# A change to a kernel

A Trainium2 kernel in raw Bass for eight cores. Each change is traced through the code before it is run; then its result is given, and at the end why.

## The inputs

From the reference program:

~~~python
D_MODEL = 1024
BATCH = 16
SEQ = 256
DEPTH = 4
DEC_BATCH = 4
DEC_SEQ = 1024
PAST_LEN = 256
GRID_W = 64
Q_BLOCK = 128
HA = 4
DA = 64
HB = 8
KVB = 2
DB = 64
HC = 8
DC = 64
NA_ROWS = 8
NA_COLS = 16
D_FF = 4 * D_MODEL
N_BRANCH = 3
ROPE_BASE = 10000.0
EPS = 1e-6
NEG = -1e30
QA = 2 * HA * DA
KA = 2 * HA * DA
VA = HA * 2 * DA
QB = HB * DB
KB = KVB * DB
VB = KVB * DB
QC = HC * DC
KC = HC * DC
VC = HC * DC
D_IN = QA + KA + VA + QB + KB + VB + QC + KC + VC + N_BRANCH * D_MODEL
SPLIT_IDX = (QA, QA + KA, QA + KA + VA, QA + KA + VA + QB, QA + KA + VA + QB + KB,
             QA + KA + VA + QB + KB + VB, QA + KA + VA + QB + KB + VB + QC,
             QA + KA + VA + QB + KB + VB + QC + KC, QA + KA + VA + QB + KB + VB + QC + KC + VC)
OUT_A = HA * 2 * DA
OUT_B = HB * DB
OUT_C = HC * DC
def setup_inputs(seed: int = 0) -> dict:
    key = jax.random.key(seed)
    ks = jax.random.split(key, 32)
    f32 = jnp.float32
    def nrm(k, shape, scale):
        return jax.random.normal(k, shape, f32) * scale
    L = PAST_LEN
    return {
        "x_prompt": nrm(ks[0], (BATCH, SEQ, D_MODEL), 1.0),
        "x_sample": nrm(ks[1], (DEC_BATCH, DEC_SEQ, D_MODEL), 1.0),
        "c": nrm(ks[2], (DEC_BATCH, D_MODEL), 1.0),
        "cache_a_k": nrm(ks[3], (DEC_BATCH, DEPTH, L, 2 * HA, DA), 1.0),
        "cache_a_v": nrm(ks[4], (DEC_BATCH, DEPTH, L, HA, 2 * DA), 1.0),
        "cache_b_k": nrm(ks[5], (DEC_BATCH, DEPTH, L, KVB, DB), 1.0),
        "cache_b_v": nrm(ks[6], (DEC_BATCH, DEPTH, L, KVB, DB), 1.0),
        "cache_c_k": nrm(ks[7], (DEC_BATCH, DEPTH, L, HC, DC), 1.0),
        "cache_c_v": nrm(ks[8], (DEC_BATCH, DEPTH, L, HC, DC), 1.0),
        "c_ctx": nrm(ks[9], (D_MODEL,), 1.0),
        "w_mod": nrm(ks[10], (DEPTH, D_MODEL, 6 * D_MODEL), D_MODEL ** -0.5),
        "b_mod": nrm(ks[11], (DEPTH, 6 * D_MODEL), 0.02),
        "g_norm1": 1.0 + nrm(ks[12], (DEPTH, D_MODEL), 0.1),
        "g_norm2": 1.0 + nrm(ks[13], (DEPTH, D_MODEL), 0.1),
        "w_in": nrm(ks[14], (DEPTH, D_MODEL, D_IN), D_MODEL ** -0.5),
        "b_gate": nrm(ks[15], (DEPTH, N_BRANCH * D_MODEL), 0.02),
        "lambda_qk": nrm(ks[16], (DEPTH, 4, DA), 0.1),
        "g_subln": 1.0 + nrm(ks[17], (DEPTH, 2 * DA), 0.1),
        "g_qnorm": 1.0 + nrm(ks[18], (DEPTH, DB), 0.1),
        "g_knorm": 1.0 + nrm(ks[19], (DEPTH, DB), 0.1),
        "rel_bias": nrm(ks[20], (DEPTH, HC, 2 * NA_ROWS - 1, 2 * NA_COLS - 1), 0.1),
        "w_branch_a": nrm(ks[21], (DEPTH, OUT_A, D_MODEL), OUT_A ** -0.5),
        "w_branch_b": nrm(ks[22], (DEPTH, OUT_B, D_MODEL), OUT_B ** -0.5),
        "w_branch_c": nrm(ks[23], (DEPTH, OUT_C, D_MODEL), OUT_C ** -0.5),
        "w_out": nrm(ks[24], (DEPTH, D_MODEL, D_MODEL), D_MODEL ** -0.5),
        "w_ff1": nrm(ks[25], (DEPTH, D_MODEL, D_FF), D_MODEL ** -0.5),
        "w_ff2": nrm(ks[26], (DEPTH, D_FF, D_MODEL), D_FF ** -0.5),
        "g_final": 1.0 + nrm(ks[27], (D_MODEL,), 0.1),
    }
~~~

## The kernel

This version passes the check below. Parts that the changes do not touch are left out, as marked.

~~~python
import itertools
import math
from collections import namedtuple
from contextlib import ExitStack
import numpy as np
import concourse.bass as bass
import concourse.mybir as mybir
from concourse.bass_utils import run_bass_kernel_spmd
F32 = mybir.dt.float32
BF16 = mybir.dt.bfloat16
AF = mybir.ActivationFunctionType
ALU = mybir.AluOpType
# ... lines 13 to 22 left out
NSTG = 3
WSLOT = 4096
C_QA, C_KA, C_VA, C_QB, C_KB, C_VB, C_QC, C_KC, C_VC, C_G = 0, 512, 1024, 1536, 2048, 2176, 2304, 2816, 3328, 3840
_SM = {}
_off = 0
for _n, _w in (("cvec", 8), ("bmod", 4 * 48), ("gn1", 32), ("gn2", 32), ("gfin", 8), ("bgate", 4 * 24),
               ("gsub", 4), ("gq", 4), ("gk", 4), ("mb", 20)):
    _SM[_n] = (_off, _w)
    _off += _w
# ... lines 32 to 36 left out
EC_AT = {(0, 0): (0, 0), (0, 1): (640, 0), (1, 0): (0, 0), (1, 1): (896, 4)}
NP = 5
LAG = 3
CTXW = {"A": (0, 4, 512), "B": (512, 1, 128), "C": (640, 4, 512)}
# ... lines 41 to 44 left out
        self.sem = es.enter_context(nc.semaphore(name))
# ... lines 46 to 48 left out
    def done(self, *key):
        self.count += 1
        self.table[key] = self.count
        return 1
    def at(self, *key):
        return self.known[key] if self.known else 1
def proj_items():
    a = [("A", "v", t, 0) for t in range(4)]
    for i, (d, j) in enumerate((("k", 0), ("k", 2), ("q", 0), ("q", 2))):
        a += [("A", d, j, 0), ("A", d, j + 1, 0), ("A", "v", 4 + i, 0), ("B", "q", i, 0)]
    a += [("A", "k", 0, 1), ("A", "k", 1, 1), ("B", "q", 0, 1), ("A", "k", 2, 1), ("A", "k", 3, 1), ("B", "q", 1, 1),
          ("B", "k", 0, 0), ("A", "q", 0, 1), ("A", "q", 1, 1), ("B", "k", 0, 1), ("A", "q", 2, 1), ("A", "q", 3, 1),
          ("B", "q", 2, 1), ("B", "q", 3, 1), ("B", "v", 0, 0), ("B", "v", 1, 0)]
# ... lines 62 to 67 stand in the diff
OORD = [(c, h) for h in range(2) for c in range(8)]
FORD = [(j, h) for h in range(2) for j in range(8)] + [(j, h) for j in range(8, 32) for h in range(2)]
EORD = [(c, h) for c in range(4) for h in range(2)] + [(c, h) for h in range(2) for c in range(4, 8)]
XORD = [(k, h) for k in range(8) for h in range(2)]
def norm_order(l, w):
    return OORD if w else EORD if l else XORD
def merge_order():
    return [(c, h, br) for cg in range(4) for br in range(3) for c in (2 * cg, 2 * cg + 1) for h in range(2)]
def dense_order():
    out = []
    for l in range(DEPTH):
        out += [("P", l) + t for t in PROJ["AB"]]
# ... lines 80 to 86 left out
DENSE_NO = {n: i for i, n in enumerate(DENSE)}
def weight_blocks():
    out = []
    def mod(l, b):
        out.append((("mod", l, b), ("M", l, b)))
    for b in range(4):
        mod(0, b)
    for l in range(DEPTH):
        out.append((("v", l, "A"), ("P", l, "A", "v", 7, 0)))
        out.append((("k", l, "A"), ("P", l, "A", "k", 3, 1)))
        out.append((("q", l, "B"), ("P", l, "B", "q", 3, 1)))
        out.append((("q", l, "A"), ("P", l, "A", "q", 3, 1)))
        out.append((("kv", l, "B"), ("P", l, "B", "v", 1, 0)))
# ... lines 100 to 102 left out
        out.append((("k", l, "C"), ("P", l, "C", "k", 3, 1)))
        out.append((("q", l, "C"), ("P", l, "C", "q", 3, 1)))
        out.append((("v", l, "C"), ("P", l, "C", "v", 7, 0)))
        for cg in range(4):
            for br in range(3):
                out.append((("g", l, cg, br), ("B", l, 2 * cg + 1, 1, br)))
        for cb in range(2):
            out.append((("o", l, cb), ("O", l, cb * 4 + 3, 1)))
        for b in range(8):
            out.append((("f", l, b), ("F", l, 4 * b + 3, 1)))
# ... lines 113 to 116 left out
        for c in range(8):
            out.append((("e", l, c), ("E", l, c, 1)))
# ... lines 119 to 123 left out
WNO = {b: i for i, (b, _) in enumerate(WBLK)}
Step = namedtuple("Step", "mix j qp parts col first last g")
Step.__doc__ = """Scores of one tile of Q (two heads, a half of the partitions each) with keys: 512 columns a head.
parts: (key tile, first query of the half, queries, first column of the step) each; col: the exponential's
bias; g: number of the unit (a tile of Q and a half)."""
def attention_steps(mix):
# ... lines 130 to 134 left out
    for g, (j, qp) in enumerate(units):
# ... lines 136 to 139 left out
        for hq in range(2):
            qs = 2 * qp + hq
            for ks in sorted({kt // 2 for kt in C_KT[qs]}) if mix == "C" else own:
                todo.append((((2 * ks + 1, hq * 256, 256, 0), (2 * ks, hq * 256, 256, 256)), ks * 4 + qs))
        for i, (parts, col) in enumerate(todo):
            steps.append(Step(mix, j, qp, parts, col, i == 0, i == len(todo) - 1, g))
    return steps
STEPS = attention_steps("A") + attention_steps("B") + attention_steps("C")
# ... lines 148 to 159 stand in the diff
TILE_ENDS = {i: [t for t, k in f if k == 7] for i, f in FILL.items()}
MOD_AT = {10 * g + 6: 4 + g for g in range(8)}
def build(known):
    nc = bass.Bass("TRN2", target_bir_lowering=False)
    es = ExitStack()
    with es:
        def din(name, shape):
            return nc.dram_tensor(name, list(shape), F32, kind="ExternalInput").ap()
        def dout(name, shape):
            return nc.dram_tensor(name, list(shape), F32, kind="ExternalOutput").ap()
# ... lines 170 to 189 left out
        def sb(name, shape, dt):
            return es.enter_context(nc.sbuf_tensor(name, list(shape), dt))
# ... lines 192 to 213 left out
        stage = sb("stage", [128, NSTG, 512], F32)
        rcb = sb("rcb", [128, 512], F32)
        Onb = sb("onb", [128, 2, 512], F32)
        dfb = sb("dfb", [128, 2, 512], F32)
        ps = es.enter_context(nc.psum_tensor("psall", [128, 8, 512], F32))
        def tally(name):
            t = Tally(es, nc, name, known)
            tallies.append(t)
            names.append(name)
# ... lines 223 to 234 left out
        EVA = tally("act_evicted")
# ... lines 236 to 241 left out
        EVD = tally("dve_evicted")
        T2D = tally("rot_read")
        FIN = tally("dve_tile_done")
        XND = tally("xnorm_done")
        AND = tally("attn_dve")
# ... lines 247 to 251 left out
        ONE = tally("ones_done")
        def dsem(name):
            return es.enter_context(nc.semaphore(name))
        w_a = [dsem(f"weights_a{i}") for i in range(NSLOT)]
        s_sm, s_cos, s_sin, s_lq, s_perm, s_ident = [dsem(n) for n in ("ld_sm", "ld_cos", "ld_sin", "ld_lq", "ld_perm",
                                                                     "ld_ident")]
        s_x = [dsem(f"ld_x{k}") for k in range(8)]
# ... lines 259 to 265 stand in the diff
        def KT(mix, j, c0, c1):
            o = (KBOFF if mix == "B" else KOFF) + j * 1280
            return arena[:, o + c0:o + c1]
        def Vt(mix, kt, c0, c1):
            if mix == "C" and kt >= 8:
                return dfb[:, :, :].rearrange("p a b -> p (a b)").bitcast(BF16)[:, kt % 8 * 768 + c0:kt % 8 * 768 + c1]
            o = VOFF + kt * 512 if mix == "A" else VBOFF + kt * 192 if mix == "B" else VCOFF[kt]
            return arena[:, o + c0:o + c1]
        def Vpairs(mix, kt, n):
            v = Vt(mix, kt, 0, 1)
            return bass.AP(v.tensor, v.offset, [list(v.ap[0]), [192, n], [128, 2], [1, 64]])
        def Vones(mix, kt, n):
            v = Vt(mix, kt, 64, 65)
            return bass.AP(v.tensor, v.offset, [list(v.ap[0]), [192, n], [1, 64]])
        def ECt(g, c0, c1):
            t = tf[:, g % 2 * 3:g % 2 * 3 + 3, :].rearrange("p a b -> p (a b)").bitcast(BF16)
            return t[:, c0:c1]
        def OT(c, c0, c1):
            return arena[:, OOFF + c * 1024 + c0: OOFF + c * 1024 + c1]
        def YT(c, c0, c1):
            return arena[:, c * 1024 + c0: c * 1024 + c1]
        def smc(name, a, b=None):
            o, _ = _SM[name]
            return sm[:, o + a: o + (a + 1 if b is None else b)]
        def bank(name):
# ... lines 291 to 307 stand in the diff
            n = DENSE_NO[name] - 4
            if n < 0:
# ... lines 310 to 316 stand in the diff
        def wait_weights(pe, b):
            i = WNO[b]
            pe.wait_ge(w_a[i % NSLOT], 16 * (i // NSLOT + 1))
        def pe_mod(pe, l, b, bk=7):
            wait_weights(pe, ("mod", l, b))
            wv = wpart(("mod", l, b), 0, 8, 512)
            for jj in range(4):
                j = b * 4 + jj
                for k in range(8):
                    i = pe.matmul(ps[:, bk, j:j + 1], wv[:, k, jj * 128:(jj + 1) * 128], cs[:, k:k + 1], start=k == 0,
# ... lines 327 to 333 left out
        def pe_rotate(pe, l, t):
            r = ROPES.index(t)
            name = ("P", l) + t
            if t[0] == "B":
                bs = [x for x in ROPES if x[0] == "B"]
# ... lines 339 to 341 left out
                    pe.wait_ge(LND.sem, LND.at("P", l, *bs[b - 2]))
                pe.matmul(ps[:, 6 + b % 2, :], bones[:, :], sqb[:, b % 2, :], start=True, stop=True).then_inc(
                    AUX.sem, AUX.done("bn", *name))
            pe.wait_ge(TMP.sem, TMP.at(*name))
            if r >= 2:
                pe.wait_ge(T2D.sem, T2D.at("P", l, *ROPES[r - 2]))
            pe.matmul(ps[:, 4 + r % 2, :], permb[:, :], tmpb[:, r % 2, :], start=True, stop=True).then_inc(
                AUX.sem, AUX.done("pm", *name))
        def pe_proj(pe, l):
            seen = set()
            for i, t in enumerate(PROJ["AB"]):
# ... lines 353 to 360 left out
                if dst == "v" and mix == "A":
                    for k in range(8):
                        pe.wait_ge(HTD.sem, HTD.at(l, 0, k, j // 4))
                        mm = pe.matmul(bank(name), hT[:, k, j * 128:(j + 1) * 128], wv[:, k, :], start=k == 0,
                                       stop=k == 7)
                elif dst == "v":
                    for x in range(4):
                        for k in range(8):
                            mm = pe.matmul(bank(name)[:, x * 128:(x + 1) * 128],
                                           hT[:, k, (4 * j + x) * 128:(4 * j + x + 1) * 128], wv[:, k, 128:256],
                                           start=k == 0, stop=k == 7)
                else:
                    for k in range(8):
                        mm = pe.matmul(bank(name), wv[:, k, j * 128:(j + 1) * 128], hT[:, k, h * 512:(h + 1) * 512],
# ... lines 375 to 378 left out
                if i and PROJ["AB"][i - 1][1] != "v":
                    pe_rotate(pe, l, PROJ["AB"][i - 1])
        def c_bank(t):
            return ps[:, 6 + PROJ["C"].index(t) % 2, :]
        def pe_fill(pe, l, ip):
            for t, k in FILL.get(ip, []):
                _, dst, j, h = t
                b = (dst, l, "C")
                if k == 0:
                    wait_weights(pe, b)
                    i = PROJ["C"].index(t)
                    if i >= 2:
                        pe.wait_ge(EVD.sem, EVD.at("P", l, *PROJ["C"][i - 2]))
                    elif i:
                        pe.wait_ge(AND.sem, AND.at("s", l, "A", 7))
                    else:
                        pe.wait_ge(AND.sem, AND.at("o", l, "A", 6))
# ... lines 396 to 402 left out
                    mm.then_inc(MMD.sem, MMD.done("P", l, *t))
        def pe_scores(pe, l, ip):
            st = STEPS[ip]
            if ip >= 2:
                pe.wait_ge(EXP.sem, EXP.at(l, ip - 2))
            else:
                n = DENSE_NO[("P", l) + PROJ["AB"][-1]]
# ... lines 410 to 415 left out
            if cbias:
                k1, q0, _, _ = st.parts[0]
                c0, ub = EC_AT[(st.qp, q0 // 256)]
                u0 = c0 + (6 - 2 * k1 + 8 * st.qp - ub) * 64 + q0
                if (ip - C_FIRST) % 7 == 2:
                    pe.wait_ge(s_ec[st.g % 2], 16 * (4 * l + st.g // 2 + 1))
                for x in range(2):
                    t = ECt(st.g, x * 1536 + u0, x * 1536 + u0 + 128)
                    b = bass.AP(t.tensor, t.offset, [list(t.ap[0]), [128, 2], [1, 256]])
                    pe.matmul(ps[:, 2 * (ip % 2) + x, :], identb[:, :], b, start=True, stop=False)
            for kt, q0, n, o in st.parts:
                stop = not cbias or o + n == 512
                for x in range(2):
                    p = slice(64 * x, 64 * x + 64)
                    i = pe.matmul(ps[:, 2 * (ip % 2) + x, o:o + n],
# ... lines 431 to 434 left out
        def wait_values(pe, l, st):
            if st.mix == "A":
                if st.g >= 1:
                    pe.wait_ge(AND.sem, AND.at("c", l, st.g - 1))
                if st.g >= 2:
                    pe.wait_ge(AND.sem, AND.at("s" if st.g % 2 else "o", l, "A", st.g - 2))
            elif st.mix == "B":
                pe.wait_ge(AND.sem, AND.at("x", l, st.g - 1) if st.g else AND.at("c", l, 7))
            elif st.g >= 2:
                pe.wait_ge(AND.sem, AND.at("o", l, "C", st.g - 2))
            elif st.g == 1:
                for t in PROJ["C"][-2:]:
                    pe.wait_ge(EVD.sem, EVD.at("P", l, *t))
            else:
                pe.wait_ge(AND.sem, AND.at("x", l, 7))
        def vbank(st, x):
            return 4 + x + (2 * (st.g % 2) if st.mix == "C" else 0)
        def v_and_ones(st, kt, x):
            c = 64 * x + (192 * st.j if st.mix == "C" else 0)
            return Vt(st.mix, kt, c, c + 128)
        def pe_values(pe, l, ip):
            st = STEPS[ip]
            pe.wait_ge(EXP.sem, EXP.at(l, ip))
            if st.first:
                wait_values(pe, l, st)
            for kt, q0, n, o in st.parts:
                stop = st.last and o + n == 512
                for x in range(2):
                    h = 2 * (st.j % 2) + x
                    i = pe.matmul(ps[:, vbank(st, x), q0:q0 + n],
                                  Vt("A", kt, h * 128, h * 128 + 128) if st.mix == "A" else v_and_ones(st, kt, x),
                                  pring[:, ip % NP, x, o:o + n], start=st.first, stop=stop)
# ... lines 467 to 471 left out
            for kt, q0, n, o in st.parts:
                stop = st.last and o + n == 512
                for x in range(2):
                    i = pe.matmul(ps[64 * x:64 * x + 64, 6 + st.g % 2, q0:q0 + n], ones[:, 0:64],
                                  pring[:, ip % NP, x, o:o + n], start=st.first, stop=stop)
            i.then_inc(PVD.sem, PVD.done(l, ip))
        def pe_subln(pe, l, g):
            pe.wait_ge(SQD.sem, SQD.at("sub", l, g))
            for x in range(2):
                i = pe.matmul(ps[64 * x:64 * x + 64, 7, :], ones[:, 0:64], sqb[:, g // 2 % 2 * 2 + x, :], start=True,
                              stop=True)
            i.then_inc(AUX.sem, AUX.done("sub", l, g))
        def subln_due(ip, after):
            if 0 <= ip - after < B_FIRST and STEPS[ip - after].last and STEPS[ip - after].g % 2:
                return STEPS[ip - after].g
            return None
        def pe_attention(pe, l):
            for ip in range(N_STEPS + LAG):
                if ip == 0:
                    pe.wait_ge(FIN.sem, FIN.at("P", l, "A", "q", 3, 1))
                    pe.wait_ge(KRD.sem, KRD.at("P", l, "A", "k", 3, 1))
                    pe.wait_ge(s_ck["A"], 16 * (l + 1))
                elif ip == B_FIRST:
                    pe.wait_ge(FIN.sem, FIN.at("P", l, "B", "q", 3, 1))
                    pe.wait_ge(KRD.sem, KRD.at("P", l, "B", "k", 0, 1))
                    pe.wait_ge(s_ck["B"], 16 * (l + 1))
                elif ip == C_FIRST:
                    pe.wait_ge(CKD.sem, CKD.at("P", l, "C", "q", 3, 1))
                    pe.wait_ge(s_ck["C"], 16 * (l + 1))
                if ip < N_STEPS:
                    pe_scores(pe, l, ip)
                if ip == LAG:
                    pe.wait_ge(EVA.sem, EVA.at("P", l, "A", "v", 7, 0))
# ... lines 505 to 511 stand in the diff
                for m, first in (("A", 0), ("B", B_FIRST), ("C", C_FIRST)):
                    if ip == first + LAG:
                        for i in range(2):
                            pe.wait_ge(s_cv[m][i], 16 * (l + 1))
                pe_fill(pe, l, ip)
                for s in VALUES_AT.get(ip, []):
                    pe_values(pe, l, s)
                if subln_due(ip, 9) is not None:
                    pe_subln(pe, l, subln_due(ip, 9))
        def pe_merge(pe, l):
            for c, h, br in merge_order():
# ... lines 523 to 529 left out
                for k in range(8):
                    i = pe.matmul(bank(("G", l, c, h, br)), gv[:, k, cc * 128:(cc + 1) * 128],
# ... lines 532 to 534 left out
                if (c, h, br) == (0, 0, 2):
                    pe.wait_ge(AND.sem, AND.at("o", l, "C", 7))
                for k in range(4):
                    i = pe.matmul(bank(("B", l, c, h, br)), bv[:, k, cc * 128:(cc + 1) * 128],
                                  OT(br * 4 + k, h * 512, (h + 1) * 512), start=k == 0, stop=k == 3)
                i.then_inc(MMD.sem, MMD.done("B", l, c, h, br))
        def pe_wo(pe, l):
            for n, (c, h) in enumerate(OORD):
# ... lines 543 to 547 left out
                for k in range(8):
                    if c == 0:
                        pe.wait_ge(YRD.sem, YRD.at(l, k, h, 2))
                    i = pe.matmul(bank(("O", l, c, h)), wv[:, k, (c % 4) * 128:(c % 4 + 1) * 128],
# ... lines 552 to 555 left out
        def pe_ffn(pe, l):
            for n, (j, h) in enumerate(FORD):
# ... lines 558 to 563 left out
                for k in range(8):
                    if j == 0:
                        pe.wait_ge(HTD.sem, HTD.at(l, 1, k, h))
                    i = pe.matmul(bank(("F", l, j, h)), wv[:, k, jj * 128:(jj + 1) * 128],
# ... lines 568 to 575 left out
            for n, (c, h) in enumerate(EORD):
# ... lines 577 to 580 left out
                for j in range(32):
                    if c == 0:
                        pe.wait_ge(HRD.sem, HRD.at("F", l, j, h))
                    i = pe.matmul(bank(("E", l, c, h)), wv[:, j, :],
# ... lines 585 to 606 left out
        def act_square_x(act, l, w, n):
            k, h = norm_order(l, w)[n]
            if w == 1:
                act.wait_ge(EVD.sem, EVD.at("O", l, k, h))
            elif l:
                act.wait_ge(EVD.sem, EVD.at("E", l - 1, k, h))
            elif h == 0:
# ... lines 614 to 624 left out
            act.activation(out=r, in_=r, func=AF.Exp, scale=-0.5).then_inc(RSD.sem, RSD.done("N", l, w, h))
        def act_h(act, l, w, k, h):
            par = l % 2
            if k == 0 and h == 0:
                act.wait_ge(MTD.sem, MTD.at(l, "a2" if w else "a1"))
            act.wait_ge(XND.sem, XND.at(l, w, k, h))
            act.activation(out=hT[:, k, h * 512:(h + 1) * 512], in_=tf[:, k % 4, :], func=AF.Identity,
# ... lines 632 to 641 stand in the diff
                    eng.wait_ge(KRD.sem, KRD.at("P", *prev))
        def act_tile(act, l, t):
            mix, dst, j, h = t
            name = ("P", l) + t
            act.wait_ge(MMD.sem, MMD.at(*name))
            if dst == "v":
# ... lines 648 to 656 stand in the diff
                bs = [x for x in ROPES if x[0] == "B"]
                b = bs.index(t)
                if b >= 2:
                    act.wait_ge(AUX.sem, AUX.at("bn", "P", l, *bs[b - 2]))
                act.activation(out=sqb[:, b % 2, :], in_=bank(name), func=AF.Square).then_inc(SQD.sem, SQD.done(*name))
            if r >= 2:
                act.wait_ge(AUX.sem, AUX.at("pm", "P", l, *ROPES[r - 2]))
            act.activation(out=tmpb[:, r % 2, :], in_=bank(name), func=AF.Identity,
                           scale=1.0 if mix == "A" else smc("gq" if dst == "q" else "gk", l)).then_inc(
                TMP.sem, TMP.done(*name))
        def act_tile_rstd(act, l, t):
            name = ("P", l) + t
            s = rope_row(t)
            b = [x for x in ROPES if x[0] == "B"].index(t)
            act.wait_ge(AUX.sem, AUX.at("bn", *name))
            act.activation(out=tf[:, s + 1, :], in_=ps[:, 6 + b % 2, :], func=AF.Ln, bias=epsc[:, 0:1],
# ... lines 673 to 676 left out
        def act_tile_keys(act, l, t):
            mix, _, j, h = t
            name = ("P", l) + t
            act.wait_ge(FIN.sem, FIN.at(*name))
            act.activation(out=KT(mix, j, h * 512, (h + 1) * 512), in_=stage_of((l,) + t), func=AF.Identity).then_inc(
                KRD.sem, KRD.done(*name))
        def act_proj(act, l):
            items = PROJ["AB"]
            for i, t in enumerate(items):
# ... lines 686 to 691 left out
                if i and items[i - 1][:2] in (("B", "q"), ("B", "k")):
                    act_tile_rstd(act, l, items[i - 1])
                if i >= 2 and items[i - 2][1] == "k":
                    act_tile_keys(act, l, items[i - 2])
        def act_exp(act, l, ip):
# ... lines 697 to 699 left out
            act.activation(out=pring[:, ip % NP, :, :], in_=ps[:, 2 * (ip % 2):2 * (ip % 2) + 2, :], func=AF.Exp,
                           bias=smc("mb", STEPS[ip].col), scale=0.125).then_inc(EXP.sem, EXP.done(l, ip))
        def act_epilogue(act, l, ip):
            st = STEPS[ip]
            g = st.g
            out = ps[:, 6 + g % 2, :] if st.mix == "A" else rcb[:, :]
            if st.mix == "A":
                act.wait_ge(PVD.sem, PVD.at(l, ip))
            else:
                act.wait_ge(AND.sem, AND.at("r", l, st.mix, g))
# ... lines 710 to 712 left out
        def act_square(act, l, g):
            act.wait_ge(AND.sem, AND.at("d", l, g))
            s = g // 2 % 2 * 2
            act.activation(out=sqb[:, s:s + 2, :], in_=dfb[:, :, :], func=AF.Square).then_inc(
                SQD.sem, SQD.done("sub", l, g))
        def act_subln(act, l, g):
            act.wait_ge(AUX.sem, AUX.at("sub", l, g))
            act.activation(out=ps[:, 7, :], in_=ps[:, 7, :], func=AF.Ln, bias=epsc[:, 0:1],
                           scale=1.0 / 128).then_inc(LND.sem, LND.done("sub", l, g))
            act.wait_ge(LND.sem, LND.at("sub", l, g))
            act.activation(out=ps[:, 7, :], in_=ps[:, 7, :], func=AF.Exp, scale=-0.5).then_inc(
                RSD.sem, RSD.done("sub", l, g))
        def act_attention(act, l):
            for ip in range(N_STEPS + 4):
                if ip < N_STEPS:
                    act_exp(act, l, ip)
                for late, mixes in ((3, "A"), (4, "BC")):
                    if 0 <= ip - late < N_STEPS and STEPS[ip - late].last and STEPS[ip - late].mix in mixes:
# ... lines 731 to 735 left out
        def act_merge(act, l):
            order = merge_order()
            for n, t in enumerate(order):
                c, _, br = t
                act.wait_ge(MMD.sem, MMD.at("G", l, *t))
                if n >= 4:
                    if order[n - 4][2] == 0:
                        act.wait_ge(EVD.sem, EVD.at("B", l, *order[n - 4]))
                    else:
                        act.wait_ge(YRD.sem, YRD.at(l, *order[n - 4]))
                act.activation(out=tf[:, n % 4, :], in_=bank(("G", l) + t), func=AF.Sigmoid,
                               bias=smc("bgate", l * 24 + br * 8 + c)).then_inc(EVA.sem, EVA.done("G", l, *t))
# ... lines 748 to 755 left out
        def act_relu(act, l, n):
# ... lines 757 to 759 left out
            act.activation(out=tf[:, 4 + n % 4, :], in_=bank(("F", l) + FORD[n]), func=AF.Relu).then_inc(
                EVA.sem, EVA.done("F", l, *FORD[n]))
# ... lines 762 to 801 left out
        def dve_start(dve):
# ... lines 803 to 809 left out
            dve.tensor_scalar(out=identb[:, :], in0=identb[:, :], scalar1=8.0, scalar2=None, op0=ALU.mult).then_inc(
# ... lines 811 to 815 left out
            for l in range(DEPTH):
                lam_init = 0.8 - 0.6 * math.exp(-0.3 * l)
                b0 = l * 256
                dve.tensor_tensor(out=lsm[:, 0:64], in0=lqv[:, b0:b0 + 64], in1=lqv[:, b0 + 64:b0 + 128], op=ALU.mult)
                dve.tensor_tensor(out=lsm[:, 64:128], in0=lqv[:, b0 + 128:b0 + 192], in1=lqv[:, b0 + 192:b0 + 256],
                                  op=ALU.mult).then_inc(DVS.sem, DVS.done("prod", l))
# ... lines 822 to 830 left out
                dve.tensor_scalar(out=gsl[:, l:l + 1], in0=smc("gsub", l), scalar1=1.0 - lam_init, scalar2=None,
                                  op0=ALU.mult).then_inc(DVS.sem, DVS.done("gsl", l))
            dve.wait_ge(DVS.sem, DVS.at("gsl", DEPTH - 1))
        def dve_mod(dve, l, part):
            par = l % 2
            c0, c1 = (0, 16) if part == 0 else (16, 48)
            dve.wait_ge(MOD.sem, MOD.at(l, 11 if part else 3))
            dve.tensor_tensor(out=mT[:, par, c0:c1], in0=ps[:, 7, c0:c1], in1=smc("bmod", l * 48 + c0, l * 48 + c1),
# ... lines 839 to 841 left out
            dve.scalar_tensor_tensor(out=modA[:, par, part * 8:part * 8 + 8],
                                     in0=mT[:, par, part * 24 + 8:part * 24 + 16], scalar=1.0,
                                     in1=smc(g, l * 8, l * 8 + 8), op0=ALU.add, op1=ALU.mult).then_inc(
                MTD.sem, MTD.done(l, name))
        def dve_mod_block(dve, b):
            ip = [i for i, x in MOD_AT.items() if x == b][0]
            dve.wait_ge(MOD.sem, MOD.at(0, b))
            dve.tensor_tensor(out=mT[:, 0, 4 * b:4 * b + 4], in0=ps[:, 2 * (ip % 2), 4 * b:4 * b + 4],
                              in1=smc("bmod", 4 * b, 4 * b + 4), op=ALU.add).then_inc(MTD.sem, MTD.done(0, "block", b))
            if b == 11:
                dve.wait_ge(MTD.sem, MTD.at(0, "block", 11))
                dve.scalar_tensor_tensor(out=modA[:, 0, 8:16], in0=mT[:, 0, 32:40], scalar=1.0, in1=smc("gn2", 0, 8),
                                         op0=ALU.add, op1=ALU.mult).then_inc(MTD.sem, MTD.done(0, "a2"))
        def dve_xnorm(dve, l, w, k, h):
            if k == 0:
                dve.wait_ge(RSD.sem, RSD.at("N", l, w, h))
            if h or k >= 4:
                dve.wait_ge(HTD.sem, HTD.at(l, w, *((k - 4, h) if k >= 4 else (k + 4, 0))))
            dve.tensor_tensor(out=tf[:, k % 4, :], in0=xT[:, k, h * 512:(h + 1) * 512],
                              in1=rstd[:, h * 512:(h + 1) * 512], op=ALU.mult).then_inc(XND.sem, XND.done(l, w, k, h))
        def dve_tile(dve, l, t):
            mix, dst, j, h = t
# ... lines 864 to 877 stand in the diff
                if mix == "A":
                    i = dve.tensor_tensor(out=o, in0=bank(name), in1=cosT[:, c0:c1], op=ALU.mult)
                else:
                    i = dve.scalar_tensor_tensor(out=o, in0=bank(name), scalar=smc("gq" if dst == "q" else "gk", l),
                                                 in1=cosT[:, c0:c1], op0=ALU.mult, op1=ALU.mult)
                i.then_inc(EVD.sem, EVD.done(*name))
        def dve_tile_out(dve, l, t):
# ... lines 885 to 888 left out
            return stage_of((l,) + t)
        def dve_tile_rotated(dve, l, t):
            name = ("P", l) + t
            mix, _, _, h = t
            r = ROPES.index(t)
            a, b = tf[:, rope_row(t) + 2, :], tf[:, rope_row(t) + 3, :]
            dve.wait_ge(AUX.sem, AUX.at("pm", *name))
            dve.tensor_tensor(out=b, in0=ps[:, 4 + r % 2, :], in1=sinT[:, h * 512:(h + 1) * 512], op=ALU.mult).then_inc(
                T2D.sem, T2D.done(*name))
            dve.wait_ge(T2D.sem, T2D.at(*name))
# ... lines 899 to 901 left out
            else:
                dve.tensor_tensor(out=a, in0=a, in1=b, op=ALU.add).then_inc(T2D.sem, T2D.done("sum", *name))
        def dve_tile_scaled(dve, l, t):
            name = ("P", l) + t
            s = rope_row(t)
            dve.wait_ge(T2D.sem, T2D.at("sum", *name))
            dve.wait_ge(RSD.sem, RSD.at(*name))
            dve.tensor_tensor(out=dve_tile_out(dve, l, t), in0=tf[:, s + 2, :], in1=tf[:, s + 1, :],
                              op=ALU.mult).then_inc(FIN.sem, FIN.done(*name))
        def dve_proj(dve, l):
            items = PROJ["AB"]
# ... lines 913 to 915 left out
            for i, t in enumerate(items):
                prev = items[i - 1] if i and items[i - 1][1] != "v" else None
                if prev:
                    dve_tile_rotated(dve, l, prev)
                dve_tile(dve, l, t)
                if prev and prev[0] == "B":
                    dve_tile_scaled(dve, l, prev)
# ... lines 923 to 925 left out
        def dve_c_tile(dve, l, t):
            _, dst, j, h = t
            name = ("P", l) + t
            c0, c1 = h * 512, (h + 1) * 512
            dve.wait_ge(MMD.sem, MMD.at(*name))
            if dst == "q":
                dve.tensor_copy(out=QT("C", j, c0, c1), in_=c_bank(t)).then_inc(EVD.sem, EVD.done(*name))
                dve.wait_ge(EVD.sem, EVD.at(*name))
# ... lines 934 to 936 left out
            dve.tensor_copy(out=stage_of((l,) + t), in_=c_bank(t)).then_inc(EVD.sem, EVD.done(*name))
            dve.wait_ge(EVD.sem, EVD.at(*name))
            if dst == "k":
                i = dve.tensor_copy(out=KT("C", j, c0, c1), in_=stage_of((l,) + t))
            else:
                i = dve.tensor_copy(out=Vpairs("C", j, 4),
                                    in_=stage_of((l,) + t).rearrange("p (t x c) -> p t x c", t=4, x=2))
            i.then_inc(CKD.sem, CKD.done(*name))
        def dve_epilogue(dve, l, ip):
# ... lines 946 to 951 stand in the diff
            dve.wait_ge(RCP.sem, RCP.at(l, "A", g))
            for x in range(2):
                r = ps[64 * x:64 * x + 64, 6 + g % 2, :]
                for y in range(2):
                    p = slice(64 * y, 64 * y + 64)
                    if g % 2 == 0:
                        i = dve.tensor_tensor(out=Onb[p, x, :], in0=Onb[p, x, :], in1=r, op=ALU.mult)
                    else:
                        i = dve.scalar_tensor_tensor(out=dfb[p, x, :], in0=dfb[p, x, :], scalar=neglam[p, l:l + 1],
                                                     in1=r, op0=ALU.mult, op1=ALU.mult)
            i.then_inc(AND.sem, AND.done("o", l, "A", g))
            if g % 2 == 1:
                dve.wait_ge(AND.sem, AND.at("o", l, "A", g))
                dve.tensor_tensor(out=dfb[:, :, :], in0=dfb[:, :, :], in1=Onb[:, :, :], op=ALU.add).then_inc(
                    AND.sem, AND.done("d", l, g))
        def dve_sums(dve, l, ip):
            st = STEPS[ip]
            g = st.g
            dve.wait_ge(PVD.sem, PVD.at(l, ip))
            if g or st.mix == "C":
# ... lines 972 to 997 stand in the diff
            hp, qp = g // 4, g // 2 % 2
            for x in range(2):
                for y in range(2):
                    p = slice(64 * y, 64 * y + 64)
                    i = dve.scalar_tensor_tensor(out=OT(2 * hp + x, qp * 512, (qp + 1) * 512)[p, :], in0=dfb[p, x, :],
                                                 scalar=gsl[p, l:l + 1], in1=ps[64 * x:64 * x + 64, 7, :], op0=ALU.mult,
                                                 op1=ALU.mult)
            i.then_inc(AND.sem, AND.done("s", l, "A", g))
        def dve_attention(dve, l):
            for ip in range(N_STEPS + 5):
                if l == 0 and ip in MOD_AT:
                    dve_mod_block(dve, MOD_AT[ip])
                if 0 <= ip - 3 < N_STEPS and STEPS[ip - 3].last:
                    if STEPS[ip - 3].mix == "A":
# ... lines 1012 to 1016 left out
                if ip >= 5 and STEPS[ip - 5].last and STEPS[ip - 5].mix != "A":
# ... lines 1018 to 1020 left out
        def dve_merge(dve, l):
            for n, t in enumerate(merge_order()):
# ... lines 1023 to 1025 left out
                dve.wait_ge(EVA.sem, EVA.at("G", l, *t))
                dve.wait_ge(MMD.sem, MMD.at("B", l, *t))
                dve.tensor_tensor(out=acc if br == 0 else gate, in0=bank(("B", l) + t), in1=gate, op=ALU.mult).then_inc(
                    EVD.sem, EVD.done("B", l, *t))
                if br == 0:
                    continue
                dve.wait_ge(EVD.sem, EVD.at("B", l, *t))
# ... lines 1033 to 1038 left out
        def dve_residual(dve, l, kind, c, h):
# ... lines 1040 to 1042 left out
            dve.scalar_tensor_tensor(out=xs, in0=bank((kind, l, c, h)), scalar=mT[:, l % 2, col + c:col + c + 1], in1=xs,
                                     op0=ALU.mult, op1=ALU.add).then_inc(EVD.sem, EVD.done(kind, l, c, h))
# ... lines 1045 to 1051 left out
        def dve_hidden(dve, l, n):
            j, h = FORD[n]
            dve.wait_ge(EVA.sem, EVA.at("F", l, j, h))
            dve.tensor_tensor(out=arena[:, j * 1024 + h * 512:j * 1024 + (h + 1) * 512], in0=tf[:, 4 + n % 4, :],
                              in1=tf[:, 4 + n % 4, :], op=ALU.mult).then_inc(HRD.sem, HRD.done("F", l, j, h))
        def dve_y(dve, k, h):
# ... lines 1058 to 1060 left out
            dve.scalar_tensor_tensor(out=stage_of(("y", k, h)), in0=xT[:, k, h * 512:(h + 1) * 512],
                                     scalar=smc("gfin", k), in1=rstd[:, h * 512:(h + 1) * 512], op0=ALU.mult,
                                     op1=ALU.mult).then_inc(FIN.sem, FIN.done("y", k, h))
# ... lines 1064 to 1098 left out
        def pool_weights(pool, b):
# ... lines 1100 to 1110 left out
            elif kind in ("q", "k", "v"):
                src = wqkv_d[l, QKV_NO[(kind, b[2])]]
            elif kind == "kv":
                src = wkvb_d[l]
            elif kind == "g":
                src = wgb_d[l, b[2] * 3 + b[3]]
            elif kind == "o":
                src = wo_d[l, b[2]]
            elif kind == "f":
# ... lines 1120 to 1124 left out
        def pool_context(pool, l, mix):
            row, nj, _ = CTXW[mix]
            vrow, vn = CTXV[mix]
            if mix == "C":
                pool.wait_ge(PVD.sem, PVD.at(l, B_FIRST - 1))
                pool.wait_ge(AND.sem, AND.at("s", l, "A", 7))
            elif l:
# ... lines 1132 to 1136 left out
            for t in range(2):
                pool.dma_start(out=Vt(mix, 8 + t, 0, vn), in_=cv_d[l, t * 128:(t + 1) * 128, vrow:vrow + vn]).then_inc(
                    s_cv[mix][t], 16)
            if mix == "B":
                pool.memset(Vones("B", 0, 8), 1.0).then_inc(ONE.sem, ONE.done(l, "B"))
            elif mix == "C":
                pool.memset(Vones("C", 0, 24), 1.0)
                pool.memset(Vones("C", 6, 8), 1.0).then_inc(ONE.sem, ONE.done(l, "C"))
        def pool_bias(pool, l, g):
            if g == 0:
                pool.wait_ge(FIN.sem, FIN.at("P", l, *ROPES[-1]))
                pool.wait_ge(FIN.sem, FIN.at("P", l, *ROPES[-2]))
            elif g > 1:
                pool.wait_ge(SCD.sem, SCD.at(l, C_FIRST + 7 * (g - 1) - 1))
            pool.dma_start(out=ECt(g, 0, 3072), in_=rbx_d[l, g]).then_inc(
                s_ec[g % 2], 16)
        def gpsimd_program(pool):
            pool.dma_start(out=permb[:, :], in_=perm_d[:, :]).then_inc(s_perm, 16)
            pool.dma_start(out=identb[:, :], in_=ident_d[:, :]).then_inc(s_ident, 16)
            for b, _ in WBLK:
# ... lines 1157 to 1160 left out
                elif b[0] == "kv":
                    pool_bias(pool, b[1], 0)
                    pool_bias(pool, b[1], 1)
                elif b[0] == "v" and b[2] == "C":
                    pool_context(pool, b[1], "C")
                elif b[0] == "g" and b[2:] == (1, 0):
                    for g in range(2, 8):
                        pool_bias(pool, b[1], g)
        def sync_program(sp):
            sp.dma_start(out=sm[:, :], in_=sm_d[:, :]).then_inc(s_sm, 16)
            sp.dma_start(out=tf[:, 0:2, :].rearrange("p a b -> p (a b)"), in_=lqb_d[:, :]).then_inc(s_lq, 16)
            for k in range(8):
                sp.dma_start(out=xT[:, k, :], in_=xT_d[k * 128:(k + 1) * 128, :]).then_inc(s_x[k], 16)
            sp.dma_start(out=cosT[:, :], in_=cos_d[:, :]).then_inc(s_cos, 16)
            sp.dma_start(out=sinT[:, :], in_=sin_d[:, :]).then_inc(s_sin, 16)
            for l in range(DEPTH):
                for t in PROJ["AB"] + PROJ["C"]:
                    mix, dst, j, h = t
                    row, _, vn = CTXW[mix]
                    name = ("P", l) + t
                    if dst == "q":
                        continue
                    if mix == "C":
                        sp.wait_ge(EVD.sem, EVD.at(*name))
                    elif dst == "k":
# ... lines 1186 to 1192 stand in the diff
                    elif mix == "B":
                        sp.dma_start(out=nv_d[l, j * 512:(j + 1) * 512, row:row + vn].rearrange("(t p) c -> p t c", p=128),
                                     in_=stage_of((l,) + t).rearrange("p (t c) -> p t c", t=4)).then_inc(s_done, 16)
                    else:
                        sp.dma_start(out=nv_d[l, j * 128:(j + 1) * 128, row:row + vn],
                                     in_=stage_of((l,) + t)).then_inc(s_done, 16)
            for h in range(2):
# ... lines 1200 to 1209 stand in the diff
        scalar_program(nc.scalar)
        vector_program(nc.vector)
    return nc, {n: t.table for n, t in zip(names, tallies)}
def build_program():
    _, counted = build({})
    nc, again = build(counted)
    assert counted == again
# ... lines 1217 to 1241 left out
def _rbx_table(rel_bias):
# ... lines 1243 to 1251 left out
    c0 = np.clip(cq - 8, 0, 48)
    win = (ck[:, None] >= c0[None, :]) & (ck[:, None] < c0[None, :] + 16)
# ... lines 1254 to 1262 left out
def _prep(inputs):
    f = lambda a: np.ascontiguousarray(np.asarray(a, dtype=np.float32))
    I = {k: f(v) for k, v in inputs.items()}
# ... lines 1266 to 1299 left out
    w_gb = [np.concatenate([tiles(wi[:, :, C_G + br * 1024:C_G + (br + 1) * 1024], 256), tiles(I[n], 256)], axis=3)
            for br, n in enumerate(("w_branch_a", "w_branch_b", "w_branch_c"))]
# ... lines 1302 to 1313 left out
    for c in range(NCORE):
# ... lines 1315 to 1334 left out
        maps.append(m)
# ... lines 1336 to 1341 left out
def kernel(**inputs):
    maps = _prep(inputs)
    nc = _get_prog()
    res = run_bass_kernel_spmd(nc, maps, core_ids=list(range(NCORE)))
# ... lines 1346 to 1356 left out
    def vout(c0, c1, hh, dd):
        out = np.empty((16, DEPTH, 256, hh, dd), np.float32)
        for j in range(4):
            a = nv[j][:, :, c0:c1]
# ... lines 1361 to 1365 left out
~~~

## The check

Each version is built for the chip and then run in the instruction-level simulator with its race detector on. The run must end, and the outputs must be finite and agree with the reference within bounds. A version can fail by a data race, a semaphore race, a deadlock, NaN or inf, wrong values, a read of memory that it has not written, or a refusal by the build. The simulator fills memory that was never written with NaN and refuses most reads of bytes that still belong to an earlier tile.

## Change 1, to the kernel above

~~~diff
--- before.py
+++ after.py
@@ -62,6 +62,7 @@
     c = [("C", d, j, h) for d in "kq" for j in range(4) for h in range(2)] + [("C", "v", t, 0) for t in range(8)]
     return {"AB": a, "C": c}
 PROJ = proj_items()
+DVE_VALUES = [("A", "v", t, 0) for t in range(4)]
 ROPES = [t for t in PROJ["AB"] if t[1] != "v"]
 def rope_row(t):
     return 4 * ((ROPES.index(t) + 1) % 2)
@@ -148,12 +149,12 @@
 B_FIRST, C_FIRST, N_STEPS = 80, 160, len(STEPS)
 VALUES_AT = {}
 for _s, _st in enumerate(STEPS):
-    VALUES_AT.setdefault(_s + LAG + (1 if _st.mix == "A" and _st.first and _st.g else 0), []).append(_s)
-FILL_FROM = B_FIRST + 8
+    VALUES_AT.setdefault(_s + LAG + (1 if _st.first and (_st.mix == "A" and _st.g or _st.mix == "B" or _st.mix == "C" and _st.g == 0) else 0), []).append(_s)
+FILL_FROM = B_FIRST + 11
 FILL = {}
 _n = 0
-for _i, _w in enumerate(list(itertools.accumulate(2 if STEPS[_ip - LAG].first else 1 for _ip in range(FILL_FROM, C_FIRST)))):
-    while _n * (C_FIRST - FILL_FROM + 7) < _w * 8 * len(PROJ["C"]):
+for _i, _w in enumerate(list(itertools.accumulate(2 if STEPS[_ip - LAG].first or STEPS[_ip - LAG - 1].first else 1 for _ip in range(FILL_FROM, C_FIRST)))):
+    while _n * (C_FIRST - FILL_FROM + 14) < _w * 8 * len(PROJ["C"]):
         FILL.setdefault(FILL_FROM + _i, []).append((PROJ["C"][_n // 8], _n % 8))
         _n += 1
 assert _n == 8 * len(PROJ["C"])
@@ -259,7 +260,7 @@
         s_ck = {m: dsem(f"ld_ck{m}") for m in MIXES}
         s_cv = {m: [dsem(f"ld_cv{m}{t}") for t in range(2)] for m in MIXES}
         s_ec = [dsem("ld_bias0"), dsem("ld_bias1")]
-        s_st = [dsem(f"stored{i}") for i in range(NSTG)]
+        s_st = [dsem(f"stored{i}") for i in range(NSTG + 4)]
         def QT(mix, j, c0, c1):
             o = (QBOFF if mix == "B" else QOFF) + j * 1024
             return arena[:, o + c0:o + c1]
@@ -291,17 +292,23 @@
             return ps[:, DENSE_NO[name] % 4, :]
         def wpart(b, off, nk, ncols):
             return wring[:, WNO[b] % NSLOT, off:off + nk * ncols].rearrange("p (k n) -> p k n", k=nk)
-        stage_no = {}
+        slots = [stage[:, i, :] for i in range(NSTG)] + [t[:, i, :] for t in (Onb, dfb) for i in range(2)]
+        stage_at, users = {}, [[] for _ in slots]
+        def stage_place(name, i):
+            stage_at[name] = (i, len(users[i]))
+            users[i].append(name)
         for l in range(DEPTH):
-            for t in PROJ["AB"] + PROJ["C"]:
-                if t[1] != "q":
-                    stage_no[(l,) + t] = len(stage_no)
-        for h in range(2):
-            for k in range(8):
-                stage_no[("y", k, h)] = len(stage_no)
-        stage_names = list(stage_no)
+            for n, t in enumerate([t for t in PROJ["AB"] if t[1] != "q"]):
+                stage_place((l,) + t, n % len(slots))
+            for n, t in enumerate([t for t in PROJ["C"] if t[1] != "q"]):
+                stage_place((l,) + t, n % NSTG)
+        for n, (h, k) in enumerate(itertools.product(range(2), range(8))):
+            stage_place(("y", k, h), n % len(slots))
         def stage_of(name):
-            return stage[:, stage_no[name] % NSTG, :]
+            return slots[stage_at[name][0]]
+        def wait_slots_stored(eng, l):
+            for i in range(NSTG, len(slots)):
+                eng.wait_ge(s_st[i], 16 * (1 + max(n for x, (k, n) in stage_at.items() if k == i and x[0] == l)))
         def nbank(h):
             return ps[:, 6 if h else 4, :]
         def wait_bank(pe, name):
@@ -310,7 +317,7 @@
                 return
             wait_evicted(pe, DENSE[n])
         def wait_evicted(pe, prev):
-            if prev[0] in "GF" or (prev[0] == "P" and prev[2:4] == ("A", "v") and prev[4] >= 4):
+            if prev[0] in "GF" or (prev[0] == "P" and prev[3] == "v" and prev[2:] not in DVE_VALUES):
                 pe.wait_ge(EVA.sem, EVA.at(*prev))
             else:
                 pe.wait_ge(EVD.sem, EVD.at(*prev))
@@ -505,7 +512,7 @@
                     pe.wait_ge(EVD.sem, EVD.at("P", l, "A", "v", 3, 0))
                 elif ip == B_FIRST + LAG:
                     pe.wait_ge(ONE.sem, ONE.at(l, "B"))
-                    pe.wait_ge(EVD.sem, EVD.at("P", l, "B", "v", 1, 0))
+                    pe.wait_ge(EVA.sem, EVA.at("P", l, "B", "v", 1, 0))
                 elif ip == C_FIRST + LAG:
                     pe.wait_ge(ONE.sem, ONE.at(l, "C"))
                     pe.wait_ge(CKD.sem, CKD.at("P", l, "C", "v", 7, 0))
@@ -632,10 +639,10 @@
                            bias=mT[:, par, w * 24 + k:w * 24 + k + 1],
                            scale=modA[:, par, w * 8 + k:w * 8 + k + 1]).then_inc(HTD.sem, HTD.done(l, w, k, h))
         def wait_stage(eng, name):
-            i = stage_no[name]
-            if i >= NSTG:
-                eng.wait_ge(s_st[i % NSTG], 16 * (i // NSTG))
-                prev = stage_names[i - NSTG]
+            i, n = stage_at[name]
+            if n:
+                eng.wait_ge(s_st[i], 16 * n)
+                prev = users[i][n - 1]
                 if prev[1] == "C":
                     eng.wait_ge(CKD.sem, CKD.at("P", *prev))
                 elif prev[2] == "k":
@@ -648,9 +655,12 @@
                 wait_stage(act, (l,) + t)
                 act.activation(out=stage_of((l,) + t), in_=bank(name), func=AF.Identity).then_inc(
                     STA.sem, STA.done(*name))
-                if mix == "A" and j >= 4:
+                if mix == "A" and t not in DVE_VALUES:
                     act.activation(out=Vt("A", j, 0, 512), in_=bank(name), func=AF.Identity).then_inc(
                         EVA.sem, EVA.done(*name))
+                elif mix == "B":
+                    act.activation(out=Vpairs("B", 4 * j, 4), in_=bank(name).rearrange("p (t x c) -> p t x c", t=4, x=2),
+                                   func=AF.Identity).then_inc(EVA.sem, EVA.done(*name))
                 return
             r = ROPES.index(t)
             if mix == "B":
@@ -864,14 +874,10 @@
             name = ("P", l) + t
             c0, c1 = h * 512, (h + 1) * 512
             if dst == "v":
-                if mix == "A" and j >= 4:
+                if t not in DVE_VALUES:
                     return
                 dve.wait_ge(STA.sem, STA.at(*name))
-                if mix == "A":
-                    i = dve.tensor_copy(out=Vt("A", j, 0, 512), in_=bank(name))
-                else:
-                    i = dve.tensor_copy(out=Vpairs("B", 4 * j, 4), in_=bank(name).rearrange("p (t x c) -> p t x c", t=4, x=2))
-                i.then_inc(EVD.sem, EVD.done(*name))
+                dve.tensor_copy(out=Vt("A", j, 0, 512), in_=bank(name)).then_inc(EVD.sem, EVD.done(*name))
             else:
                 o = tf[:, rope_row(t) + 2, :]
                 dve.wait_ge(TMP.sem, TMP.at(*name))
@@ -946,6 +952,8 @@
             st = STEPS[ip]
             g = st.g
             dst = dfb if g % 2 else Onb
+            if g == 0:
+                wait_slots_stored(dve, l)
             dve.wait_ge(VLD.sem, VLD.at(l, g))
             dve.tensor_copy(out=dst[:, :, :], in_=ps[:, 4:6, :]).then_inc(AND.sem, AND.done("c", l, g))
             dve.wait_ge(AND.sem, AND.at("c", l, g))
@@ -972,26 +980,22 @@
                 dve.wait_ge(AND.sem, AND.at("o", l, st.mix, g - 1) if g else AND.at("o", l, "B", 7))
             else:
                 dve.wait_ge(AND.sem, AND.at("d", l, 7))
+            if st.mix == "B":
+                dve.tensor_copy(out=Onb[:, :, :], in_=ps[:, 4:6, :]).then_inc(AND.sem, AND.done("x", l, g))
+                dve.wait_ge(AND.sem, AND.at("x", l, g))
             for x in range(2):
-                i = dve.tensor_copy(out=rcb[64 * x:64 * x + 64, :], in_=ps[64 - 64 * x:128 - 64 * x, vbank(st, x), :])
+                s = slice(64 - 64 * x, 128 - 64 * x)
+                i = dve.tensor_copy(out=rcb[64 * x:64 * x + 64, :], in_=Onb[s, x, :] if st.mix == "B" else ps[s, vbank(st, x), :])
             i.then_inc(AND.sem, AND.done("r", l, st.mix, g))
-            if st.mix == "B":
-                for x in range(2):
-                    p = slice(64 * x, 64 * x + 64)
-                    i = dve.tensor_copy(out=Onb[p, g % 2, :], in_=ps[p, vbank(st, x), :])
-                i.then_inc(AND.sem, AND.done("x", l, g))
         def dve_scaled(dve, l, ip):
             st = STEPS[ip]
             g, c0, c1 = st.g, st.qp * 512, (st.qp + 1) * 512
             dve.wait_ge(RCP.sem, RCP.at(l, st.mix, g))
-            if st.mix == "B":
-                dve.wait_ge(AND.sem, AND.at("x", l, g))
-                i = dve.tensor_tensor(out=OT(4 + st.j, c0, c1), in0=Onb[:, g % 2, :], in1=rcb[:, :], op=ALU.mult)
-            else:
-                for x in range(2):
-                    p = slice(64 * x, 64 * x + 64)
-                    i = dve.tensor_tensor(out=OT(8 + st.j, c0, c1)[p, :], in0=ps[p, vbank(st, x), :], in1=rcb[p, :],
-                                          op=ALU.mult)
+            for x in range(2):
+                p = slice(64 * x, 64 * x + 64)
+                i = dve.tensor_tensor(out=OT((4 if st.mix == "B" else 8) + st.j, c0, c1)[p, :],
+                                      in0=Onb[p, x, :] if st.mix == "B" else ps[p, vbank(st, x), :], in1=rcb[p, :],
+                                      op=ALU.mult)
             i.then_inc(AND.sem, AND.done("o", l, st.mix, g))
         def dve_subln(dve, l, g):
             dve.wait_ge(RSD.sem, RSD.at("sub", l, g))
@@ -1186,7 +1190,7 @@
                         sp.wait_ge(FIN.sem, FIN.at(*name))
                     else:
                         sp.wait_ge(STA.sem, STA.at(*name))
-                    s_done = s_st[stage_no[(l,) + t] % NSTG]
+                    s_done = s_st[stage_at[(l,) + t][0]]
                     if dst == "k":
                         sp.dma_start(out=nkT_d[l, row + j * 128:row + (j + 1) * 128, h * 512:(h + 1) * 512],
                                      in_=stage_of((l,) + t)).then_inc(s_done, 16)
@@ -1200,10 +1204,9 @@
                 for k in range(8):
                     sp.wait_ge(FIN.sem, FIN.at("y", k, h))
                     sp.dma_start(out=yT_d[k * 128:(k + 1) * 128, h * 512:(h + 1) * 512],
-                                 in_=stage_of(("y", k, h))).then_inc(s_st[stage_no[("y", k, h)] % NSTG], 16)
-            n = len(stage_no)
-            for i in range(NSTG):
-                sp.wait_ge(s_st[i], 16 * ((n + NSTG - 1 - i) // NSTG))
+                                 in_=stage_of(("y", k, h))).then_inc(s_st[stage_at[("y", k, h)][0]], 16)
+            for i, names in enumerate(users):
+                sp.wait_ge(s_st[i], 16 * len(names))
         sync_program(nc.sync)
         gpsimd_program(nc.gpsimd)
         tensor_program(nc.tensor)
~~~

### Trace

1. The hunks, in order.
- `DVE_VALUES` names the A v tiles 0..3.
- `VALUES_AT` now also delays the first step of each B unit and of C unit 0 by one. `FILL_FROM` becomes 91, and the fill weights and divisor change.
- `s_st` grows from 3 to 7 semaphores.
- `slots` is three `stage` rows, `Onb[:,0..1]` and `dfb[:,0..1]`. `stage_at`/`users` replace `stage_no`, and `wait_slots_stored` is new.
- `wait_evicted` and the B v wait at `B_FIRST + LAG` move to `EVA`.
- `wait_stage` is rewritten.
- ACT writes `Vpairs("B")`, and DVE stops doing it.
- `dve_epilogue` waits for the stores at g 0.
- `dve_sums`/`dve_scaled` for B copy banks 4..5 into all of `Onb`.
- The SP stores and the closing waits are re-indexed.

2. Does the fill still place every matmul? C has 16 q/k tiles and 8 v tiles, so 24·8 = 192. Steps 91..159 are 69 entries. With 10 steps a B unit, first steps are 80, 90, ..., 150, so weight 2 falls at 93, 94, 103, 104, ..., 153, 154: 14 extra. The total is 83 and the divisor is 160−91+14 = 83. At the end `_n*83 < 83*192` lets `_n` reach 192, and the assert holds. One step places at most 5 matmuls, so tile i−2 ended in a strictly earlier step than the start of tile i. The wait on its `EVD` is served by an earlier DVE trip.

3. Does the delay break the order or the ring? For first step s, `VALUES_AT[s+4]` receives s, then s+1: start=True stays first. The ring has 5 slots. Values of s at trip s+4 follow scores s+4, which need `EXP` s+2; exponential s+5 can then reuse the slot. The lines of `act_exp` ahead of its write are left out, but A already used this delay for g ≥ 1, and the dependence is acyclic. `CKD` of C v 7 is waited at 163 and the last fill is at 159.

4. The staging order. Non-q AB tiles number 20: v0..3 (n 0..3), k0, k1, v4 (4..6), k2, k3, v5 (7..9), v6, v7 (10, 11), four k of h=1 (12..15), B k (16, 17), B v (18, 19). With n%7, slots 0..5 get three users and slot 6 gets two. B k 0 1 is in slot 3 (`Onb` 0), B v 0 in slot 4 and B v 1 in slot 5 (`dfb` 0). The 16 C tiles stay in slots 0..2. Final y tiles cycle over 7 slots, h outer and k inner, as SP stores them.

5. Are waits per slot exact? First trip: v0 has n=0 and no wait. Middle: k 0 1 (n=12, slot 5, second user) waits `s_st[5] >= 16`, and `KRD` of k 1 0. Layer 1, slot 5: fourth user, waits 48; prev is B v 1 and has no other stage reader. Last: SP waits `16 * len(names)`. A second store into a slot is issued only after a writer that waited for the first, so two increments never share a wait. The DMA page of the Trainium skill warns of exactly that sharing; here it is excluded. For y, `prev[1]` is an integer or a mix, so both tests work.

6. Can DVE overwrite `Onb` while a stage tile is still in use? At g 0, `wait_slots_stored(dve, l)` waits for slots 3..6 to reach their layer maximum: layer 0 gives 48, 48, 48, 32. Keys starting with "y" never equal l, so they do not raise it. SP issues all AB stores before C stores, so these arrive without the epilogue. The other reader is `act_tile_keys` of B k 0 1 in slot 3, and the new wait does not name its `KRD`. DVE, however, waits `VLD.at(l, 0)`, from PE values that waited on `EXP`; ACT issues those exponentials after `act_proj`. The PSUM page of the Trainium skill states that the ScalarE queue is strict FIFO, so the key copy precedes them. `dfb` is written at g 1, later still. Closed.

7. Can layer l+1 staging hit live `dfb`? `Vt("C", kt >= 8)` lives in `dfb` and PE reads it in C steps. The next layer writes only after `MMD` of its projections, behind the merge, which waits `AND` "o" C 7 and follows all C values on PE. Matmuls complete in program order by the TensorE page of the Trainium skill. Within the layer, `pool_context` for C waits `AND` "s" A 7, after every A use of `dfb`, and so after the stores of step 6. Closed.

8. B v on ACT: `act.activation(out=Vpairs("B", 4 * j, 4), in_=bank(name)...` has shape [128,4,2,64] on both sides, PSUM in and bf16 SBUF out: legal. It follows the stage copy on the same engine, both only reading the bank. The `Vones` memset touches columns 64..127 of each 192, while the pairs write 0..63 and 128..191: disjoint. `EVA.done` is added for both j, and PE waits B v 1 before its first B values, so both halves are covered.

9. Does any wait still ask `EVD` of B v? `wait_evicted` tests `prev[3] == "v"` and `prev[2:] not in DVE_VALUES`; for ("P", l, "B", "v", 1, 0) that selects `EVA`. A v 0..3 keep `EVD`. C tiles use `c_bank`, and `pe_fill` names `EVD` itself. The body of `pe_scores` for ip < 2 is partly left out; it computes `n` from `DENSE_NO`, which suits a call to `wait_evicted`, but that call is not visible.

10. B sums. x=0 puts values on partitions 0..63 of bank 4 and sums on 64..127; x=1 is reversed in bank 5. `Onb[:, :, :]` takes both banks, and AND "x" is then waited. `rcb[0:64]` takes `Onb[64:128, 0]` and `rcb[64:128]` takes `Onb[0:64, 1]`: the sums. Scaling uses `Onb[p, x, :]` with `rcb[p, :]`: values, both inputs on one start partition, so no quadrant hazard. The values are unchanged.

11. Is `Onb` reused early? Sums of g wait for "o" B g−1, whose multiply read `Onb`; g 0 waits "d" l 7, whose add read it last. PE unit g waits "x" g−1, and C 0 waits "x" 7, so banks 4..5 are free. In DVE order, sums come at last+3, scaled at last+5 and the next sums at last+13. PE asks for "x" at last+5, while DVE produces it from `PVD` of last, issued at PE trip last+3: no cycle. The one remaining rcb reader, ACT's reciprocal, waits "r", which now follows "x".

12. Names: `names` in the closing SP loop is local to `sync_program`, so the outer list survives. No tile is added to memory.

13. Nothing followed to a failure. The riskiest access is the DVE copy into `Onb` over a slot that still held projection outputs. `wait_slots_stored(dve, l)` closes it for the stores, and the `EXP` chain closes it for the key copies. What remains is unprinted lines, chiefly in `pe_scores`. The forecast is a pass.

Verdict before the run: it passes the check (chance of passing: 86 in 100).

### Result

The version failed with a data race.

~~~text
PsumBankConflict: PSUM bank conflict (core 0): PE WRITE(psall) and the earlier DVE READ(psall) both use PSUM bank 5, partitions 0-31, and nothing orders them: the earlier instruction is DVE instruction #139 and engine PE is only synchronized with DVE instructions through #137.
Prior Instruction I-28625 : DVE TensorTensor out=[dt.float32@tf_set+1536:[[4096, 128], [1, 512]]] in=[dt.float32@psall_set+2560:[[4096, 128], [1, 512]], dt.float32@sin_s_set+512:[[1024, 128], [1, 512]]] op=AluOpType.mult  update:S[rot_read]++1
Current Instruction I-1638 :  PE Matmult out=[dt.float32@psall_set+2560:[[4096, 128], [1, 512]]] in=[dt.bfloat16@pring_set+512:[[5120, 128], [1, 512]], dt.bfloat16@arena_set+13440:[[32768, 128], [1, 128]]] start_tensor_calc=True stop_tensor_calc=False tile_size=(128, 128) tile_position=(0, 0) 
~~~

## Trying a fix

The PE line is a values matmul with start=True: `psall` offset 2560 is bank 5, `pring` slot 0, x=1, so A unit 0. The DVE line, #139, is the `rot_read` multiply of `dve_tile_rotated`: odd r, h=1, `tf` row 3. That fits `ROPES[25]`, B q 3 1, the last of 26. DVE runs it before its old B v copies, so the `EVD` waits on those covered it. `if t not in DVE_VALUES:` with the new `wait_evicted` moved them to ACT's `EVA`. PE's sync, #137, is likely the `EVD` of B q 3 1, issued one `dve_tile_scaled` before #139. A unit 0 in `wait_values` names no DVE read. A repair has to supply the last `T2D` there, before banks 4 and 5 are both written; by DVE order it covers `ROPES[24]` too.

~~~diff
--- before.py
+++ after.py
@@ -442,4 +442,6 @@
         def wait_values(pe, l, st):
             if st.mix == "A":
+                if st.g == 0:
+                    pe.wait_ge(T2D.sem, T2D.at("P", l, *ROPES[-1]))
                 if st.g >= 1:
                     pe.wait_ge(AND.sem, AND.at("c", l, st.g - 1))
~~~

The wait puts both last rotation reads before the first values matmul in every layer. DVE reaches that multiply from `AUX` "pm", which PE issued in `pe_proj`, so no cycle forms, and the later "sum" increments follow in DVE order. Banks 6 and 7 stay covered by ACT order and `EXP`. The remaining risk is a second order that the old B v `EVD` gave to a line not printed; none shows in the printed ones, so a pass is likely. Chance of passing: 85 in 100.

The patched version passed the check.

The run confirms that this wait removes the report and that no second fault shows in the simulator; the patched version was not run on a chip. It cures the fault and keeps change 1, giving up only the overlap of the first A values with that rotation read. The `ip == LAG` branch could hold the wait too. "so A unit 0" does not follow from the message fields named there, since `ip % NP` is 0 for the first step of every A and B unit. The patch waits only before A unit 0. "the `EVD` waits on those covered it" guesses at left-out lines.

## Why change 1 failed

The rule is in the message and on the PSUM page of the Trainium skill: two engines on one bank and quadrant must be ordered. Before the change a PE wait on `EVD` of B v 0 or B v 1, likely a call of `wait_evicted` in lines left out, gave that order. The hardware does not arbitrate, so where the two overlap a chip would raise a collision error and the read could return wrong data (not run).

The trace in hindsight. Step 9 went wrong. It asked "does any wait still ask `EVD` of B v?" and checked only that each wait names the semaphore that its tile now increments, as if `EVD` of B v protected only B v's own bank. At `ip == LAG` the printed PE waits are `EVA` of A v 7, `EVD` of A v 3, `s_cv` of A and `EXP` of steps 0 and 1; none of them reaches the rotation of B q 3 1, and neither does the older `FIN` of A q 3 1 at `ip == 0`.

No step listed who last read banks 4 and 5 before the first A values; step 11 asked that only for the B and C units. Step 13 then ranked the `Onb` copy as riskiest, and its pass followed from these gaps. The patched version adds only the missing order. The recounts of steps 2, 4 and 6 hold.

To carry over. When a tile's eviction moves from one engine to another, list what else the old semaphore count proved about earlier instructions on the old engine, and check the next access by another engine to each PSUM bank, and the next conflicting access to each buffer, that those instructions used.
